# Expert weight prefetch during the routing phase: how the loads are split and where they sit relative to the last output-projection load

A Trainium2 kernel in Tile, reviewed for correctness before it was run.

## The reference

~~~python
import jax
import jax.numpy as jnp
from jax import lax
import numpy as np
D_MODEL = 1024
BATCH = 1
SEQ = 512
DEPTH = 1
N_MEM = 256
EPS = 1e-6
ML_HEADS = 4
ML_QK_DIM = 128
ML_V_DIM = D_MODEL // ML_HEADS
ML_CHUNK = 64
ML_QK_W = ML_HEADS * ML_QK_DIM
ML_V_W = ML_HEADS * ML_V_DIM
FX_HEADS = 8
FX_HEAD_DIM = D_MODEL // FX_HEADS
FX_BLOCK = 128
FX_W = FX_HEADS * FX_HEAD_DIM
XA_HEADS = 4
XA_HEAD_DIM = D_MODEL // XA_HEADS
N_GROUPS = 4
EXPERTS_PER_GROUP = 8
N_EXPERTS = N_GROUPS * EXPERTS_PER_GROUP
TOP_K = 2
D_EXPERT = D_MODEL // 2
IN_SPLITS = (ML_QK_W, ML_QK_W, ML_V_W, ML_V_W, ML_HEADS, ML_HEADS,
             FX_W, FX_W, FX_W, FX_HEADS, D_MODEL, D_MODEL)
D_IN = 2 * ML_QK_W + 2 * ML_V_W + 2 * ML_HEADS + 3 * FX_W + FX_HEADS + 2 * D_MODEL
kernel_name = 'hybrid_mlstm_fox_hmoe_block'
def _rmsnorm(x, g):
    xf = x.astype(jnp.float32)
    y = xf * lax.rsqrt(jnp.mean(xf * xf, axis=-1, keepdims=True) + EPS)
    return (y * g.astype(jnp.float32)).astype(x.dtype)
def _head_rmsnorm(y, g):
    yf = y.astype(jnp.float32)
    return yf * lax.rsqrt(jnp.mean(yf * yf, axis=-1, keepdims=True) + EPS) * g.astype(jnp.float32)
def _split_cols(z, sizes):
    parts, off = [], 0
    for s in sizes:
        parts.append(z[..., off:off + s])
        off += s
    return parts
def _to_chunks(a, n_chunks, chunk):
    b, _, h = a.shape[:3]
    a = a.reshape((b, n_chunks, chunk, h) + a.shape[3:])
    return jnp.moveaxis(a, (1, 3), (0, 2))
def _mlstm(q, k, v, i_pre, log_f):
    B, S, H, dk = q.shape
    dv = v.shape[-1]
    L = ML_CHUNK
    nc = S // L
    f32 = jnp.float32
    q = q.astype(f32)
    k = k.astype(f32) * (dk ** -0.5)
    v = v.astype(f32)
    xs = tuple(_to_chunks(a, nc, L) for a in (q, k, v, i_pre, log_f))
    causal = jnp.tril(jnp.ones((L, L), dtype=bool))
    def step(carry, inp):
        C, n, m = carry
        qc, kc, vc, ic, lfc = inp
        b = jnp.cumsum(lfc, axis=-1)
        log_d = jnp.where(causal, b[..., :, None] - b[..., None, :] + ic[..., None, :], -jnp.inf)
        log_inter = b + m[..., None]
        m_t = jnp.maximum(log_inter, jnp.max(log_d, axis=-1))
        s = jnp.einsum('bhtd,bhsd->bhts', qc, kc) * jnp.exp(log_d - m_t[..., None])
        w_inter = jnp.exp(log_inter - m_t)
        num = (jnp.einsum('bhts,bhsv->bhtv', s, vc)
               + w_inter[..., None] * jnp.einsum('bhvd,bhtd->bhtv', C, qc))
        den = jnp.sum(s, axis=-1) + w_inter * jnp.einsum('bhd,bhtd->bht', n, qc)
        h = num / jnp.maximum(jnp.abs(den), jnp.exp(-m_t))[..., None]
        b_end = b[..., -1]
        log_w = b_end[..., None] - b + ic
        m_new = jnp.maximum(b_end + m, jnp.max(log_w, axis=-1))
        w_s = jnp.exp(log_w - m_new[..., None])
        decay = jnp.exp(b_end + m - m_new)
        C_new = decay[..., None, None] * C + jnp.einsum('bhs,bhsv,bhsd->bhvd', w_s, vc, kc)
        n_new = decay[..., None] * n + jnp.einsum('bhs,bhsd->bhd', w_s, kc)
        return (C_new, n_new, m_new), h
    init = (jnp.zeros((B, H, dv, dk), f32), jnp.zeros((B, H, dk), f32), jnp.zeros((B, H), f32))
    _, hs = lax.scan(step, init, xs)
    return jnp.moveaxis(hs, (0, 2), (1, 3)).reshape(B, S, H, dv)
def _forgetting_attention(q, k, v, log_f):
    B, S, H, d = q.shape
    c = jnp.cumsum(log_f.astype(jnp.float32), axis=1).transpose(0, 2, 1)
    qh = q.transpose(0, 2, 1, 3)
    kh = k.transpose(0, 2, 1, 3)
    vh = v.transpose(0, 2, 1, 3)
    scale = d ** -0.5
    outs = []
    for blk in range(S // FX_BLOCK):
        q0 = blk * FX_BLOCK
        q1 = q0 + FX_BLOCK
        logits = jnp.einsum('bhqd,bhkd->bhqk', qh[:, :, q0:q1], kh[:, :, :q1]).astype(jnp.float32) * scale
        logits = logits + c[:, :, q0:q1, None] - c[:, :, None, :q1]
        mask = (q0 + jnp.arange(FX_BLOCK))[:, None] >= jnp.arange(q1)[None, :]
        p = jax.nn.softmax(jnp.where(mask, logits, -jnp.inf), axis=-1)
        outs.append(jnp.einsum('bhqk,bhkd->bhqd', p.astype(v.dtype), vh[:, :, :q1]))
    o = jnp.concatenate(outs, axis=2)
    return o.transpose(0, 2, 1, 3).reshape(B, S, H * d)
def _cross_attention(h, m, w_xq, w_xkv, w_xo):
    B, S, D = h.shape
    N = m.shape[1]
    q = (h @ w_xq).reshape(B, S, XA_HEADS, XA_HEAD_DIM)
    kv = m @ w_xkv
    k = kv[..., :D].reshape(B, N, XA_HEADS, XA_HEAD_DIM)
    v = kv[..., D:].reshape(B, N, XA_HEADS, XA_HEAD_DIM)
    logits = jnp.einsum('bshd,bnhd->bhsn', q, k).astype(jnp.float32) * (XA_HEAD_DIM ** -0.5)
    p = jax.nn.softmax(logits, axis=-1)
    o = jnp.einsum('bhsn,bnhd->bshd', p.astype(v.dtype), v)
    return o.reshape(B, S, D) @ w_xo
def _hier_moe(h, w_rg, b_rg, w_re, b_re, w_gate, w_up, w_down):
    B, S, D = h.shape
    f32 = jnp.float32
    t = h.reshape(B * S, D)
    g_logits = (t @ w_rg).astype(f32) + b_rg.astype(f32)
    g_prob = jax.nn.softmax(g_logits, axis=-1)
    g_idx = jnp.argmax(g_logits, axis=-1)
    g_onehot = jax.nn.one_hot(g_idx, N_GROUPS, dtype=f32)
    g_p = jnp.sum(g_prob * g_onehot, axis=-1, keepdims=True)
    e_logits = ((t @ w_re).astype(f32) + b_re.astype(f32)).reshape(-1, N_GROUPS, EXPERTS_PER_GROUP)
    e_sel = jnp.einsum('tge,tg->te', e_logits, g_onehot)
    top_v, top_i = lax.top_k(e_sel, TOP_K)
    top_w = jax.nn.softmax(top_v, axis=-1) * g_p
    expert_id = g_idx[:, None] * EXPERTS_PER_GROUP + top_i
    combine = jnp.sum(jax.nn.one_hot(expert_id, N_EXPERTS, dtype=f32) * top_w[..., None], axis=1)
    y = jnp.zeros((B * S, D), f32)
    for e in range(N_EXPERTS):
        he = jax.nn.silu(t @ w_gate[e]) * (t @ w_up[e])
        y = y + combine[:, e:e + 1] * (he @ w_down[e]).astype(f32)
    return y.astype(h.dtype).reshape(B, S, D)
def setup_inputs(seed: int = 0) -> dict:
    key = jax.random.key(seed)
    ks = jax.random.split(key, 32)
    f32 = jnp.float32
    L = DEPTH
    def nrm(k, shape, scale):
        return jax.random.normal(k, shape, f32) * scale
    def gain(k, shape):
        return 1.0 + 0.05 * jax.random.normal(k, shape, f32)
    return {
        'x': nrm(ks[0], (BATCH, SEQ, D_MODEL), 1.0),
        'mem': nrm(ks[1], (BATCH, N_MEM, D_MODEL), 1.0),
        'g_mix': gain(ks[2], (L, D_MODEL)),
        'w_in': nrm(ks[3], (L, D_MODEL, D_IN), D_MODEL ** -0.5),
        'b_ml_i': nrm(ks[4], (L, ML_HEADS), 0.1),
        'b_ml_f': jnp.linspace(3.0, 6.0, ML_HEADS, dtype=f32) + nrm(ks[5], (L, ML_HEADS), 0.1),
        'b_fx_f': jnp.linspace(1.0, 5.0, FX_HEADS, dtype=f32) + nrm(ks[6], (L, FX_HEADS), 0.1),
        'b_gate_ml': nrm(ks[7], (L, D_MODEL), 0.02),
        'b_gate_fx': nrm(ks[8], (L, D_MODEL), 0.02),
        'g_ml_head': gain(ks[9], (L, ML_V_W)),
        'w_proj_ml': nrm(ks[10], (L, ML_V_W, D_MODEL), ML_V_W ** -0.5),
        'w_proj_fx': nrm(ks[11], (L, FX_W, D_MODEL), FX_W ** -0.5),
        'w_out': nrm(ks[12], (L, D_MODEL, D_MODEL), D_MODEL ** -0.5),
        'g_xq': gain(ks[13], (L, D_MODEL)),
        'g_xmem': gain(ks[14], (L, D_MODEL)),
        'w_xq': nrm(ks[15], (L, D_MODEL, D_MODEL), D_MODEL ** -0.5),
        'w_xkv': nrm(ks[16], (L, D_MODEL, 2 * D_MODEL), D_MODEL ** -0.5),
        'w_xo': nrm(ks[17], (L, D_MODEL, D_MODEL), D_MODEL ** -0.5),
        'g_moe': gain(ks[18], (L, D_MODEL)),
        'w_rg': nrm(ks[19], (L, D_MODEL, N_GROUPS), D_MODEL ** -0.5),
        'b_rg': nrm(ks[20], (L, N_GROUPS), 0.01),
        'w_re': nrm(ks[21], (L, D_MODEL, N_EXPERTS), D_MODEL ** -0.5),
        'b_re': nrm(ks[22], (L, N_EXPERTS), 0.01),
        'w_gate': nrm(ks[23], (L, N_EXPERTS, D_MODEL, D_EXPERT), D_MODEL ** -0.5),
        'w_up': nrm(ks[24], (L, N_EXPERTS, D_MODEL, D_EXPERT), D_MODEL ** -0.5),
        'w_down': nrm(ks[25], (L, N_EXPERTS, D_EXPERT, D_MODEL), D_EXPERT ** -0.5),
        'g_final': gain(ks[26], (D_MODEL,)),
    }
def reference(x, mem, g_mix, w_in, b_ml_i, b_ml_f, b_fx_f, b_gate_ml, b_gate_fx, g_ml_head,
              w_proj_ml, w_proj_fx, w_out, g_xq, g_xmem, w_xq, w_xkv, w_xo, g_moe,
              w_rg, b_rg, w_re, b_re, w_gate, w_up, w_down, g_final):
    B, S, _ = x.shape
    f32 = jnp.float32
    for l in range(DEPTH):
        h = _rmsnorm(x, g_mix[l])
        (ml_q, ml_k, ml_v, ml_o, ml_i, ml_f,
         fx_q, fx_k, fx_v, fx_f, gt_ml, gt_fx) = _split_cols(h @ w_in[l], IN_SPLITS)
        y_ml = _mlstm(ml_q.reshape(B, S, ML_HEADS, ML_QK_DIM),
                      ml_k.reshape(B, S, ML_HEADS, ML_QK_DIM),
                      ml_v.reshape(B, S, ML_HEADS, ML_V_DIM),
                      ml_i.astype(f32) + b_ml_i[l].astype(f32),
                      jax.nn.log_sigmoid(ml_f.astype(f32) + b_ml_f[l].astype(f32)))
        y_ml = _head_rmsnorm(y_ml, g_ml_head[l].reshape(ML_HEADS, ML_V_DIM))
        y_ml = y_ml.reshape(B, S, ML_V_W).astype(x.dtype) * jax.nn.sigmoid(ml_o)
        y_fx = _forgetting_attention(fx_q.reshape(B, S, FX_HEADS, FX_HEAD_DIM),
                                     fx_k.reshape(B, S, FX_HEADS, FX_HEAD_DIM),
                                     fx_v.reshape(B, S, FX_HEADS, FX_HEAD_DIM),
                                     jax.nn.log_sigmoid(fx_f.astype(f32) + b_fx_f[l].astype(f32)))
        merged = (jax.nn.sigmoid(gt_ml + b_gate_ml[l]) * (y_ml @ w_proj_ml[l])
                  + jax.nn.sigmoid(gt_fx + b_gate_fx[l]) * (y_fx @ w_proj_fx[l]))
        x = x + merged @ w_out[l]
        x = x + _cross_attention(_rmsnorm(x, g_xq[l]), _rmsnorm(mem, g_xmem[l]),
                                 w_xq[l], w_xkv[l], w_xo[l])
        x = x + _hier_moe(_rmsnorm(x, g_moe[l]), w_rg[l], b_rg[l], w_re[l], b_re[l],
                          w_gate[l], w_up[l], w_down[l])
    return _rmsnorm(x, g_final)
_drawn_inputs = setup_inputs
def setup_inputs(seed=0):
    import zlib
    import numpy as np
    out = dict(_drawn_inputs(seed))
    spreads = {}
    factors = {'b_ml_i': 64.0,
     'b_gate_ml': 5.953,
     'b_gate_fx': 6.421,
     'g_xq': 3.392,
     'g_xmem': 4.158,
     'b_rg': 39.07,
     'b_re': 34.312,
     'g_moe': 3.833}
    for name, (base, spread) in spreads.items():
        noise = np.random.default_rng([zlib.crc32(name.encode()), seed]).standard_normal(out[name].shape)
        drawn = base * np.exp(spread * noise) if base else spread * noise
        out[name] = jnp.asarray(drawn.astype(out[name].dtype))
    for name, factor in factors.items():
        out[name] = (out[name] * factor).astype(out[name].dtype)
    return out
~~~

## The kernel before

This version deadlocked:

~~~text
DeadlockException: Deadlock detected!
Tile mw_7732 (needed by I-7733, InstDMACopy from kernel.py::804) is waiting for a slot of tag 'mw' (without tag= or offset=, a tile's tag is its name) of pool 'mraw' (bufs=10); all of that tag's slots are held by mw_7221, mw_7223, mw_7225, mw_7227, mw_7229, mw_7231, mw_7233, mw_7235, mw_7237, rsc_7276.
Tile wh_7347 (needed by I-7349, InstActivation from kernel.py::99) is waiting for a slot of tag 'wh' (without tag= or offset=, a tile's tag is its name) of pool 'wp' (bufs=2); all of that tag's slots are held by mwh_7239, mwh_7241.
If the tiles on a line above must be live at the same time, raise bufs= for their tag or give some of them another tag.
  line 1111, in kernel: with tile.TileContext(nc, schedule_with_timeline_sim=True) as tc, ExitStack() as ctx:
~~~

Parts that the change does not touch are left out, as marked.

~~~python
from contextlib import ExitStack
import numpy as np
import concourse.bass as bass
import concourse.tile as tile
from concourse import bacc, bass_utils, mybir
from concourse.masks import make_identity
F32 = mybir.dt.float32
F32R = mybir.dt.float32r
BF = mybir.dt.bfloat16
F16 = mybir.dt.float16
I32 = mybir.dt.int32
U32 = mybir.dt.uint32
AF = mybir.ActivationFunctionType
OP = mybir.AluOpType
AX = mybir.AxisListType
PSUM = bass.MemoryType.PSUM
P = 128
T = 512
NB = T // P
D = 1024
KB = D // P
EPS = 1e-6
XS = 1024.0
FAR = 1.0e6
BIG = 1.0e30
ML_H, ML_DK, ML_DV = 4, 128, 256
FX_H, FX_D = 8, 128
XA_H, XA_D = 4, 256
N_MEM = 256
NG, EPG, NE = 4, 8, 32
DE = 512
CAP = 64
NPAIR = NE // 2
MAXOV = 16
NRAW = 10
RING = "m m m m m m m m m h l r r m".split()
NAHEAD = 11
ROUT = ("a0 a1 t00 a2 t01 l00 a3 t02 l01 b0 t03 l02 v b1 l03 b2 b3 e s0 s1 w0 t10 s2 s3 w1 r0 t11 l10 w2 r1 t20 l11 X0 "
        "w3 r2 t21 l20 g0 X1 r3 t22 l21 g1 C0 t23 l22 l23 K0 g2 g3 C1 X2 K1 X3 G0 G1")
NR = 8 + NE
C_MLQ, C_MLK, C_MLV, C_MLO = 0, 512, 1024, 2048
C_FXQ, C_FXK, C_FXV = 3080, 4104, 5128
C_GML, C_GFX = 6160, 7184
class Ctx:
    pass
def emit(ctx, tc, a):
    nc = tc.nc
    V, S, G, TE, SP = nc.vector, nc.scalar, nc.gpsimd, nc.tensor, nc.sync
    consts = ctx.enter_context(tc.tile_pool(name="consts", bufs=1))
    dram = ctx.enter_context(tc.tile_pool(name="dram", bufs=1, space=bass.MemoryType.DRAM))
    accp = ctx.enter_context(tc.tile_pool(name="accp", bufs=4, space=PSUM))
    attp = ctx.enter_context(tc.tile_pool(name="attp", bufs=2, space=PSUM))
    small = ctx.enter_context(tc.tile_pool(name="small", bufs=8))
    def acc():
        return accp.tile([P, 512], F32, name="acc", tag="acc")
    def pss():
        return attp.tile([P, 512], F32, name="pss", tag="s")
    def pso():
        return attp.tile([P, 512], F32, name="pso", tag="o")
    def left(name, bufs=1):
        return tc.tile_pool(name=name, bufs=bufs, side="left", reuse_waits="tile")
    def right(name, bufs=1):
        return tc.tile_pool(name=name, bufs=bufs, side="right", reuse_waits="tile")
    ident = consts.tile([P, P], F32, name="ident")
    make_identity(nc, ident)
    colsv = consts.tile([P, 40], F32, name="colsv")
    gbias = consts.tile([36, 1], F32, name="gbias")
    hb = consts.tile([P, 16], F32, name="hb")
    mhalf = consts.tile([P, 1], F32, name="mhalf")
    V.memset(mhalf, -0.5)
    zc = consts.tile([P, P], F32, name="zc")
    V.memset(zc, 0.0)
    onec = consts.tile([P, 8], F32, name="onec")
    V.memset(onec, 1.0)
    def rpow(v, n=1, p=P):
        r = small.tile([P, n], F32, name="rpow", tag="rpow")
# ... lines 77 to 84 left out
    def load_w(src, k0, nk, c0, n):
# ... lines 86 to 89 left out
        raw = pool.tile([P, 1024], F32, name="wraw", tag="wraw", bufs=nb)
        SP.dma_start(raw.rearrange("p (j n) -> p j n", j=nk),
                     src[k0 * P:(k0 + nk) * P, c0:c0 + n].rearrange("(j p) n -> p j n", p=P))
        if i == 2:
            h = wx[1].tile([P, 1024], F32R, name="wh", tag="wraw", bufs=3)
            l = wx[1].tile([P, 1024], F32R, name="wl", tag="wraw", bufs=3)
        else:
            h = wp.tile([P, 1024], F32R, name="wh", tag="wh", bufs=2)
            l = wp.tile([P, 1024], F32R, name="wl", tag="wl", bufs=2)
# ... lines 99 to 118 left out
    class Rows:
        def __init__(self, src, c0, hh, hl, nb, evac):
            self.a = src, c0, hh, hl, nb, evac
            self.ps = [acc() for _ in range(nb // 2)]
        def load(self, k0):
            return load_w(self.a[0], k0, 4, self.a[1], 256)
        def block(self, k0, w, tb):
# ... lines 126 to 133 left out
        def half(self, k0):
            w = self.load(k0)
            for tb in range(self.a[4]):
                yield from self.block(k0, w, tb)
# ... lines 138 to 140 left out
        def loads(self):
            self.ws = [self.load(k0) for k0 in (0, 4)]
        def of_block(self, tb):
            for h in range(2):
# ... lines 145 to 158 left out
    def rstd_of(src, pool, n=D):
        junk = pool.tile([P, n], F32, name="junk", tag="junk")
        ss = small.tile([P, 1], F32, name="ss", tag="ss")
        S.activation(junk, src, AF.Square, accum_out=ss)
        v = small.tile([P, 1], F32, name="vv", tag="vv")
        V.tensor_scalar(v, ss, 1.0 / n, EPS, op0=OP.mult, op1=OP.add)
        return rpow(v)
    def bcast_vec(pool, src, name, q=G):
        t = pool.tile([P, D], F32, name=name, tag=name)
        q.dma_start(t, src.to_broadcast([P, D]))
        return t
    def norm_t(src, gb, pool, hh, hl, tb):
        r = rstd_of(src, pool)
        xn = pool.tile([P, D], F32, name="xn", tag="xn")
# ... lines 173 to 184 left out
    hH = rp.tile([P, KB, T], F32R, name="hH")
    hL = rp.tile([P, KB, T], F32R, name="hL")
    hhk = [hH[:, k] for k in range(KB)]
    hlk = [hL[:, k] for k in range(KB)]
    wg_h = consts.tile([P, KB, 36], F32R, name="wg_h")
    wg_l = consts.tile([P, KB, 36], F32R, name="wg_l")
    with left("px") as px:
        xts = []
        for tb in range(NB):
            xts.append(px.tile([P, D], F32, name="xt", tag="xt", bufs=4))
# ... lines 195 to 199 left out
        wgr = px.tile([P, KB, 36], F32, name="wgr")
# ... lines 201 to 210 left out
    acol = consts.tile([P, NB, ML_H], F32, name="acol")
    fcol = consts.tile([P, NB, ML_H], F32, name="fcol")
    rows_d = dram.tile([12, T], F32, name="rows_d")
    def gates():
        with left("pg") as pg:
# ... lines 216 to 218 left out
            z = pg.tile([36, T], F32, name="z")
            S.activation(z[0:12], ps[0:12], AF.Identity, bias=gbias[0:12, 0:1])
            S.activation(z[32:36], ps[32:36], AF.Identity, bias=gbias[32:36, 0:1])
            e = pg.tile([12, T], F32, name="e")
# ... lines 223 to 226 left out
            ar = pg.tile([4, T], F32, name="ar")
            V.tensor_copy(ar, z[32:36])
            V.memset(z, 0.0)
            cs = pg.tile([12, T], F32, name="cs")
            V.tensor_tensor_scan(cs, e, z[0:12], 0.0, OP.add, OP.add)
            V.tensor_sub(ar, ar, cs[0:4])
            mr = pg.tile([4, T], F32, name="mr")
            V.tensor_tensor_scan(mr, ar, ar, 0.0, OP.max, OP.max)
            fr = pg.tile([4, T], F32, name="fr")
# ... lines 236 to 242 left out
    def ytile():
        return (yp.tile([P, T], F32R, name="yh", tag="yh"), yp.tile([P, T], F32R, name="yl", tag="yl"))
    s_at = ExitStack()
    at = s_at.enter_context(left("at"))
    PT = [(at.tile([P, 13, P], F32R, name=f"pth{i}"), at.tile([P, 13, P], F32R, name=f"ptl{i}"))
# ... lines 248 to 255 left out
    def qk_evac(store, scale=None):
        def f(c, ps):
            h = at.tile([P, T], F32R, name="qkh", tag="qkh" + store[0], bufs=3)
            l = at.tile([P, T], F32R, name="qkl", tag="qkl" + store[0], bufs=3)
# ... lines 260 to 262 left out
    def bc_row(i):
        t = at.tile([P, T], F32, name="bc", tag="bc", bufs=2)
# ... lines 265 to 270 left out
    def ml_proj(hp):
# ... lines 272 to 275 left out
        for i in range(2):
            hd = 2 * hp + i
            vh = at.tile([P, NB, 258], F32R, name="vh", tag="vh", bufs=2)
            vl = at.tile([P, NB, 258], F32R, name="vl", tag="vl", bufs=2)
# ... lines 280 to 285 left out
            th = ml.tile([P, NB, 256], F32, name="th", tag="th", bufs=2)
# ... lines 287 to 296 left out
    def ml_head(hd, q, k, v, th):
        bc = bc_row(hd)
        ph, pl = ptile()
        for sb in range(NB):
# ... lines 301 to 305 left out
            w = at.tile([P, T], F32, name="w", tag="w", bufs=2)
# ... lines 307 to 315 left out
        for tb in range(NB):
# ... lines 317 to 320 left out
            ad = small.tile([P, 1], F32, name="ad", tag="ad")
# ... lines 322 to 324 left out
            ss = small.tile([P, 1], F32, name="hss", tag="hss")
            junk = ml.tile([P, 256], F32, name="mjunk", tag="mjunk", bufs=1)
            S.activation(junk, o[:, :256], AF.Square, scale=ad[:, 0:1], accum_out=ss)
            vv = small.tile([P, 1], F32, name="hvv", tag="hvv")
            V.tensor_scalar(vv, ss, 1.0 / ML_DV, EPS, op0=OP.mult, op1=OP.add)
            r = rpow(vv)
            sc = small.tile([P, 1], F32, name="hsc", tag="hsc")
            V.tensor_scalar(sc, r, ad[:, 0:1], 0.5, op0=OP.mult, op1=OP.mult)
            y = ml.tile([P, 256], F32, name="yr", tag="yr", bufs=4)
# ... lines 334 to 342 left out
    def fx_proj(hp):
# ... lines 344 to 346 left out
        vh = at.tile([P, NB, 256], F32R, name="fvh", tag="vh", bufs=2)
        vl = at.tile([P, NB, 256], F32R, name="fvl", tag="vl", bufs=2)
# ... lines 349 to 352 left out
    def fx_head(hd, q, k, v, v0):
        bc = bc_row(4 + hd)
        ph, pl = ptile()
        for tb in range(NB):
# ... lines 357 to 361 left out
            w = at.tile([P, T], F32, name="w", tag="w", bufs=2)
# ... lines 363 to 365 left out
            mx = small.tile([P, 1], F32, name="mx", tag="mx")
            V.reduce_max(mx, w[:, :n], axis=AX.X)
            V.tensor_scalar(mx, mx, -1.0, None, op0=OP.mult)
            sm = small.tile([P, 1], F32, name="sm", tag="sm")
# ... lines 370 to 379 left out
            b0 = 4 * sb if sb < 3 else 11
            b1 = 3 * sb + 4
            t0 = min(sb, 2) * P
            mm3(o[:, t0:], v[0][:, sb, v0:v0 + P], v[1][:, sb, v0:v0 + P],
                ph[:, b0:b1], pl[:, b0:b1], sb == 0, sb == NB - 1)
        y_fx[hd] = ytile()
        split(y_fx[hd][0], y_fx[hd][1], o)
    m0 = ml_proj(0)
    m1 = []
    for h in m0:
        ml_head(*h)
    m1 = ml_proj(1)
    for h in m1:
        ml_head(*h)
    s_ml.close()
    ap_ = rs.enter_context(right("ap"))
    A = [ap_.tile([P, T], F32, name=f"A{i}") for i in range(KB)]
    def gate_proj(c, cg, wname, y, bcol, done):
        th = [None, None]
        yh = [y[k][0] for k in range(KB)]
        yl = [y[k][1] for k in range(KB)]
        def eg(i, ps):
            nb = 2 * c + i
            th[i] = ap_.tile([P, T], F32, name="gth", tag="gth", bufs=4)
            S.activation(th[i], ps, AF.Tanh, bias=hb[:, bcol + nb:bcol + nb + 1], scale=0.5)
        def ep(i, ps):
            done(2 * c + i, th[i], ps)
        proj_cols(a["w_in"], cg + c * 256, hhk, hlk, T, eg)
        proj_cols(a[wname], c * 256, yh, yl, T, ep)
    def done_ml(nb, th, ps):
        V.scalar_tensor_tensor(A[nb], th, 1.0, ps, op0=OP.add, op1=OP.mult)
    fx = fx_proj(0)
    for c in range(4):
        gate_proj(c, C_GML, "w_proj_ml", y_ml, 0, done_ml)
    for hp in range(4):
        for h in fx:
            fx_head(*h)
        if hp < 3:
            fx = fx_proj(hp + 1)
    s_at.close()
    x1p = ctx.enter_context(left("x1p"))
    X1a = x1p.tile([P, NB, D], F32, name="x1")
    X1 = [X1a[:, tb] for tb in range(NB)]
    for tb in range(NB):
        SP.dma_start(X1[tb], a["x"][tb * P:(tb + 1) * P, :])
    s_mg = ExitStack()
    mgp = s_mg.enter_context(left("mg"))
    MG = [(mgp.tile([P, T], F32R, name=f"mgh{i}"), mgp.tile([P, T], F32R, name=f"mgl{i}"))
          for i in range(KB)]
    def done_fx(nb, th, ps):
        V.scalar_tensor_tensor(th, th, 1.0, ps, op0=OP.add, op1=OP.mult)
        V.tensor_add(th, th, A[nb])
        split(MG[nb][0], MG[nb][1], th, 0.5)
    for c in range(4):
        gate_proj(c, C_GFX, "w_proj_fx", y_fx, 8, done_fx)
    rs.close()
    r2 = ExitStack()
    kvp = r2.enter_context(right("kv"))
    KT = [(kvp.tile([P, N_MEM], F32R, name=f"kth{i}"), kvp.tile([P, N_MEM], F32R, name=f"ktl{i}"))
          for i in range(KB)]
    VM = (kvp.tile([P, 2, D], F32R, name="vmh"), kvp.tile([P, 2, D], F32R, name="vml"))
    def resid_rows(src, hs, hl_, c):
        def ev(tb, n, ps):
            x = X1a[:, tb:tb + n, c * 256:(c + 1) * 256]
            V.tensor_add(x, x, ps)
        return Rows(src, c * 256, hs, hl_, NB, ev)
    xnp = r2.enter_context(right("xn"))
    XH = xnp.tile([P, KB, T], F32R, name="XH")
    XL = xnp.tile([P, KB, T], F32R, name="XL")
    sm_ = ExitStack()
    mp = sm_.enter_context(right("mem"))
    gxm = bcast_vec(mp, a["g_xmem"], "gxm")
    MH = mp.tile([P, KB, N_MEM], F32R, name="MH")
    ML = mp.tile([P, KB, N_MEM], F32R, name="ML")
    for b in range(2):
        mt = mp.tile([P, D], F32, name="mt", tag="mt", bufs=1)
        SP.dma_start(mt, a["mem"][b * P:(b + 1) * P, :])
        norm_t(mt, gxm, mp, MH, ML, b)
    mh = [MH[:, k] for k in range(KB)]
    mlo = [ML[:, k] for k in range(KB)]
    for c in range(4):
        rw = resid_rows(a["w_out"], [m[0] for m in MG], [m[1] for m in MG], c)
        if c < 3:
            drain(rw.half(0))
            drain(rw.half(4))
            rw.done()
        else:
            rw.loads()
            for tb in range(NB):
                drain(rw.of_block(tb))
    s_mg.close()
    rt_ = router_consts(ctx, nc, a, left, colsv[:, 24:40])
    s_ot = ExitStack()
    otp = s_ot.enter_context(left("ot"))
    OT = [(otp.tile([P, T], F32R, name=f"oth{i}"), otp.tile([P, T], F32R, name=f"otl{i}"))
          for i in range(KB)]
    with right("xq") as xq:
        gxq = bcast_vec(xq, a["g_xq"], "gxq")
        for tb in range(NB):
            norm_t(X1[tb], gxq, xq, XH, XL, tb)
    for c in range(4):
        def ek(i, ps, c=c):
            split(KT[2 * c + i][0], KT[2 * c + i][1], ps)
        proj_cols(a["w_xkv"], c * 256, mh, mlo, N_MEM, ek)
    for c in range(4):
        def ev(b, n, ps, c=c):
            split(VM[0][:, b:b + n, c * 256:(c + 1) * 256], VM[1][:, b:b + n, c * 256:(c + 1) * 256], ps)
        proj_rows(a["w_xkv"], D + c * 256, mh, mlo, 2, ev)
    sm_.close()
    xh = [XH[:, k] for k in range(KB)]
    xl = [XL[:, k] for k in range(KB)]
    oth, otl = [o[0] for o in OT], [o[1] for o in OT]
    sc = XA_D ** -0.5
    with right("xa") as xa, tc.manual_schedule(engines={mybir.EngineType.PE}):
        PTX = [(xa.tile([P, 2, T], F32R, name=f"pxh{i}"), xa.tile([P, 2, T], F32R, name=f"pxl{i}"))
               for i in range(2)]
        def q_proj(hd, qs):
            def eq(i, ps):
                h = xa.tile([P, T], F32R, name="xqh", tag="xqh", bufs=4)
                l = xa.tile([P, T], F32R, name="xql", tag="xql", bufs=4)
                split(h, l, ps)
                qs.append((h, l))
            return proj_cols_g(a["w_xq"], hd * 256, xh, xl, T, eq)
        def xa_head(hd, qs, fill):
            ph, pl = PTX[hd % 2]
            pts = [pso(), pso()]
            ws = {}
            def scores(tb):
                ts = slice(tb * P, (tb + 1) * P)
                s = pss()
                for i in range(2):
                    kt = KT[2 * hd + i]
                    mm3(s[:, :N_MEM], qs[i][0][:, ts], qs[i][1][:, ts], kt[0], kt[1], i == 0, i == 1)
                mx = small.tile([P, 1], F32, name="mx", tag="mx")
                V.reduce_max(mx, s[:, :N_MEM], axis=AX.X)
                V.tensor_scalar(mx, mx, -sc, None, op0=OP.mult)
                sm = small.tile([P, 1], F32, name="sm", tag="sm")
                w = xa.tile([P, N_MEM], F32, name="xw", tag="xw", bufs=3)
                S.activation(w, s[:, :N_MEM], AF.Exp, bias=mx[:, 0:1], scale=sc, accum_out=sm)
                V.reciprocal(sm, sm)
                V.tensor_scalar(w, w, sm[:, 0:1], None, op0=OP.mult)
                ws[tb] = w
            def turn(tb):
                for m in range(2):
                    TE.transpose(pts[m][:, tb * P:(tb + 1) * P], ws[tb][:, m * P:(m + 1) * P], ident)
            scores(0)
            scores(1)
            fill(3)
            turn(0)
            scores(2)
            fill(3)
            turn(1)
            scores(3)
            fill(3)
            turn(2)
            fill(3)
            turn(3)
            for m in range(2):
                split(ph[:, m], pl[:, m], pts[m])
            fill(99)
            for c in range(2):
                o = pss()
                cs = slice(hd * 256 + c * P, hd * 256 + (c + 1) * P)
                for m in range(2):
                    mm3(o, VM[0][:, m, cs], VM[1][:, m, cs], ph[:, m], pl[:, m], m == 0, m == 1)
                split(OT[2 * hd + c][0], OT[2 * hd + c][1], o)
        qs = []
        drain(q_proj(0, qs))
        rows_o = []
        for hd in range(XA_H):
            nq = []
            if hd < XA_H - 1:
                g, per = q_proj(hd + 1, nq), 1
            else:
                def first_halves():
                    for c in range(2):
                        rows_o.append(resid_rows(a["w_xo"], oth, otl, c))
                        yield from rows_o[c].half(0)
                g, per = first_halves(), 2
            def fill(n, g=g, per=per):
                for _ in range(n * per):
                    if next(g, "end") == "end":
                        return
            xa_head(hd, qs, fill)
            qs = nq
        for rw in rows_o:
            drain(rw.half(4))
            rw.done()
    r2.close()
    mraw = ctx.enter_context(right("mraw"))
    wx[:] = [0, s_ot.enter_context(left("wx"))]
    router, experts = moe(ctx, tc, a, X1, dram, small, acc, pss, pso, left, right, ident, rpow, wp, rt_, mraw)
    rw2, rw3 = (resid_rows(a["w_xo"], oth, otl, c) for c in (2, 3))
    with tc.manual_schedule(engines={mybir.EngineType.PE, mybir.EngineType.DVE, mybir.EngineType.Activation}):
        rw2.loads()
        rw3.ws = [rw3.load(0)]
        experts.load(NAHEAD)
        for w in ROUT.split():
            n = [int(x) for x in w[1:]]
            if w[0] in "ab":
                drain(rw2.block(4 * "ab".index(w[0]), rw2.ws["ab".index(w[0])], n[0]))
            elif w == "e":
                rw2.done()
            elif w == "v":
                rw3.ws.append(rw3.load(4))
            elif w[0] == "w":
                drain(rw3.of_block(n[0]))
            else:
                router[w[0]](*n)
    s_ot.close()
    experts.run()
def router_consts(ctx, nc, a, left, gcol):
    V, S, G, TE, SP = nc.vector, nc.scalar, nc.gpsimd, nc.tensor, nc.sync
    c = Ctx()
    rc = c.pool = ctx.enter_context(left("rc"))
    gs2 = rc.tile([P, 2, KB], F32, name="gsc")
    V.tensor_scalar(gs2, gcol.rearrange("p (a j) -> p a j", a=2), 1.0 / XS, None, op0=OP.mult)
    c.gsc = gs2[:, 0]
    c.wr = rc.tile([P, KB, NR], F32, name="wr")
    SP.dma_start(c.wr, a["w_r"])
    V.tensor_mul(c.wr, c.wr, gs2[:, 1, :, None].to_broadcast([P, KB, NR]))
    c.br = rc.tile([P, NR], F32, name="br")
    G.dma_start(c.br, a["b_r"].to_broadcast([P, NR]))
    c.iot = rc.tile([P, T], F32, name="iot")
    G.iota(c.iot, pattern=[[1, T]], base=0, channel_multiplier=0, allow_small_or_imprecise_dtypes=True)
    c.iot64 = rc.tile([P, P], F32, name="iot64")
    G.iota(c.iot64.rearrange("p (a b) -> p a b", a=2), pattern=[[0, 2], [1, 64]], base=0, channel_multiplier=0,
           allow_small_or_imprecise_dtypes=True)
    c.tokn = rc.tile([P, NB], F32, name="tokn")
    G.iota(c.tokn, pattern=[[P, NB]], base=-2 * T, channel_multiplier=1, allow_small_or_imprecise_dtypes=True)
    c.wparts = rc.tile([P, NB, 2, 3], BF, name="wparts")
    c.onesb = rc.tile([P, P], BF, name="onesb")
    V.memset(c.onesb, 1.0)
    c.before = rc.tile([P, P], BF, name="before")
    G.affine_select(c.before, c.onesb, pattern=[[1, P]], compare_op=OP.is_gt, fill=0.0, base=0,
                    channel_multiplier=-1)
    c.Eb = rc.tile([P, NB, 2, NE], BF, name="eb")
    c.Ab = rc.tile([P, NB, NE], BF, name="ab")
    c.rk = rc.tile([P, NB, 2], F32, name="rk")
    c.R = rc.tile([P, NB, 2, P], F16, name="R")
    c.wf = rc.tile([P, NB, 2], F32, name="wf")
    c.gs = rc.tile([P, NB], F32, name="gs")
    c.dv = rc.tile([P, NB], F32, name="dv")
    c.pts = []
    c.code = rc.tile([P, NB, NE], F32, name="code")
    c.G0 = rc.tile([P, NB, P], F16, name="G0")
    c.GA = rc.tile([P, NB, P], F16, name="GA")
    c.tokf = rc.tile([P, NPAIR], F32, name="tokf")
    c.wsl = rc.tile([P, NPAIR], F32, name="wsl")
    return c
def moe(ctx, tc, a, X2, dram, small, acc, pss, pso, left, right, ident, rpow, wp, c, mraw):
    nc = tc.nc
    V, S, G, TE, SP = nc.vector, nc.scalar, nc.gpsimd, nc.tensor, nc.sync
    rc, iot, Eb, Ab, rk, tokf, wsl = c.pool, c.iot, c.Eb, c.Ab, c.rk, c.tokf, c.wsl
    c.XN = mraw.tile([P, 2, NB, D], F16, name="xn16", tag="xn16", bufs=1)
    def hits(out, tmp, code, tb, n=P):
        V.tensor_scalar(tmp[:, tb, :n], iot[:, :n], code[:, 0:1], None, op0=OP.is_equal)
        return V.scalar_tensor_tensor(out[:, tb, :n], iot[:, :n], code[:, 1:2], tmp[:, tb, :n],
                                        op0=OP.is_equal, op1=OP.add).ins
    c.hits = hits
    slots, tTs = [], []
    sq, lgs, m8s, ids = {}, {}, {}, {}
    ss = rc.tile([P, NB, 2], F32, name="ss")
    READY = ((0, 4), (4, 6), (6, 8))
    def turned(stage, tb):
        if not tTs:
            tTs.append(mraw.tile([P, 4, 4, P], F32, name="rsc", tag="mw", bufs=NRAW))
        k0, k1 = READY[stage]
        if stage == 0:
            return tTs[0][:, tb]
        return tTs[0][:, 2 * stage - 2 + tb // 2, tb % 2 * 2:tb % 2 * 2 + 2]
    def turn(stage, tb):
        k0, k1 = READY[stage]
        n = k1 - k0
        pt = pss()
        for j in range(n):
            TE.transpose(pt[:, j * P:(j + 1) * P], X2[tb][:, (k0 + j) * P:(k0 + j + 1) * P], ident)
        ptv = pt[:, :n * P].rearrange("p (j t) -> p j t", j=n)
        if stage == 2:
            V.tensor_copy(turned(stage, tb), ptv)
        else:
            S.activation(turned(stage, tb), ptv, AF.Copy)
    lp = []
    def logits(stage, tb):
        if not lp:
            lp.append(pso())
        k0, k1 = READY[stage]
        for k in range(k0, k1):
            TE.matmul(lp[0][:, tb * NR:(tb + 1) * NR], turned(stage, tb)[:, k - k0], c.wr[:, k],
                      start=k == 0 and tb == 0, stop=k == KB - 1 and tb == NB - 1, skip_group_check=True)
    def squares(tb, cs=slice(0, 6 * P), i=0):
        S.activation(c.XN[:, 0, tb, cs].bitcast(BF), X2[tb][:, cs], AF.Square, accum_out=ss[:, tb, i:i + 1])
    def rstd(tb):
        squares(tb, slice(6 * P, D), 1)
        v = small.tile([P, 1], F32, name="vv", tag="vv")
        V.tensor_scalar(v, ss[:, tb, 0:1], ss[:, tb, 1:2], D * EPS, op0=OP.add, op1=OP.add)
        V.tensor_scalar(v, v, 1.0 / (D * XS * XS), None, op0=OP.mult)
        sq[tb] = rpow(v)
    def parts(tb):
        xh, xl = (c.XN[:, i, tb].rearrange("p (j q) -> p j q", j=KB) for i in range(2))
        xv = X2[tb].rearrange("p (q j) -> p j q", j=KB)
        S.activation(xh, xv, AF.Copy, scale=sq[tb][:, 0:1])
        V.scalar_tensor_tensor(xl, xv, sq[tb][:, 0:1], xh, op0=OP.mult, op1=OP.subtract)
    def scaled(tb):
        h, i = tb // 2, tb % 2
        if i == 0:
            lgs[h] = rc.tile([P, 2, NR], F32, name="lg", tag="lg", bufs=2)
        V.scalar_tensor_tensor(lgs[h][:, i], lp[0][:, tb * NR:(tb + 1) * NR], sq[tb][:, 0:1], c.br,
                               op0=OP.mult, op1=OP.add)
    def choose(h):
        lg, bs = lgs[h], slice(2 * h, 2 * h + 2)
        m8 = m8s[h] = rc.tile([P, 2, 2, 8], F32, name="m8", tag="m8", bufs=2)
        i8 = rc.tile([P, 2, 2, 8], U32, name="i8", tag="i8", bufs=1)
        for i in range(2):
            V.max(m8[:, i, 0], lg[:, i, 0:8])
        for i in range(2):
            V.max_index(i8[:, i, 0], m8[:, i, 0], lg[:, i, 0:8])
        gi = rc.tile([P, 2, 1], F32, name="gi", tag="gi", bufs=1)
        V.tensor_copy(gi, i8[:, :, 0, 0:1])
        oh = rc.tile([P, 2, NG], F32, name="oh", tag="oh", bufs=1)
        V.tensor_tensor(oh, iot[:, None, :NG].to_broadcast([P, 2, NG]), gi.to_broadcast([P, 2, NG]), op=OP.is_equal)
        ex = rc.tile([P, 2, NG, EPG], F32, name="ex", tag="ex", bufs=1)
        V.tensor_mul(ex, lg[:, :, 8:].rearrange("p i (g e) -> p i g e", g=NG),
                     oh[:, :, :, None].to_broadcast([P, 2, NG, EPG]))
        es = rc.tile([P, 2, EPG], F32, name="es", tag="es", bufs=1)
        V.reduce_sum(es, ex.rearrange("p i g e -> p i e g"), axis=AX.X)
        for i in range(2):
            V.max(m8[:, i, 1], es[:, i])
        for i in range(2):
            V.max_index(i8[:, i, 1], m8[:, i, 1], es[:, i])
        idf = ids[h] = rc.tile([P, 2, 2], F32, name="idf", tag="idf", bufs=2)
        V.tensor_copy(idf, i8[:, :, 1, 0:2])
        V.scalar_tensor_tensor(idf, gi.to_broadcast([P, 2, 2]), float(EPG), idf, op0=OP.mult, op1=OP.add)
        V.tensor_tensor(Eb[:, bs], iot[:, None, None, :NE].to_broadcast([P, 2, 2, NE]),
                        idf[:, :, :, None].to_broadcast([P, 2, 2, NE]), op=OP.is_equal)
        V.tensor_add(Ab[:, bs], Eb[:, bs, 0], Eb[:, bs, 1])
    def place(h):
        bs, idf = slice(2 * h, 2 * h + 2), ids[h]
        pr = pso()
        for i in range(2):
            tb = 2 * h + i
            for t2 in range(tb + 1):
                TE.matmul(pr[:, i * NE:(i + 1) * NE], c.before if t2 == tb else c.onesb, Ab[:, t2],
                          start=t2 == 0, stop=t2 == tb)
        jk = rc.tile([P, 2, 2, NE], F32, name="jk", tag="jk", bufs=1)
        V.tensor_mul(jk, Eb[:, bs], pr[:, :2 * NE].rearrange("p (i e) -> p i e", i=2)[:, :, None, :]
                     .to_broadcast([P, 2, 2, NE]))
        V.reduce_sum(rk[:, bs], jk, axis=AX.X)
        cd = rc.tile([P, 2, 2], F32, name="cd", tag="cd", bufs=1)
        V.tensor_scalar(cd, rk[:, bs], CAP - 0.5, FAR, op0=OP.is_gt, op1=OP.mult)
        V.tensor_add(cd, cd, rk[:, bs])
        V.scalar_tensor_tensor(cd, idf, float(CAP), cd, op0=OP.mult, op1=OP.add)
        for tb in (2 * h, 2 * h + 1):
            hits(c.G0, c.GA, cd[:, tb % 2], tb)
    def numbers(h):
        bs = slice(2 * h, 2 * h + 2)
        jk = rc.tile([P, 2, 2, NE], F32, name="jk", tag="jk", bufs=1)
        rf = small.tile([P, 2, 2], F32, name="rf", tag="rf")
        V.tensor_scalar(rf, rk[:, bs], -FAR, None, op0=OP.add)
        V.tensor_mul(jk, Eb[:, bs], rf[:, :, :, None].to_broadcast([P, 2, 2, NE]))
        V.scalar_tensor_tensor(c.code[:, bs], jk[:, :, 0], FAR, jk[:, :, 1], op0=OP.add, op1=OP.add)
        Vj = rc.tile([P, 2, 2, NE], F16, name="Vj", tag="Vj", bufs=1)
        V.tensor_tensor(c.R[:, bs], c.iot64[:, None, None, :].to_broadcast([P, 2, 2, P]),
                        rk[:, bs, :, None].to_broadcast([P, 2, 2, P]), op=OP.is_equal)
        if not slots:
            slots.append(acc())
        for i in range(2):
            tb = 2 * h + i
            V.tensor_scalar(Vj[:, i], Eb[:, tb], c.tokn[:, tb:tb + 1], None, op0=OP.mult)
            for j in range(2):
                TE.matmul(slots[0][:, :NE], c.R[:, tb, j], Vj[:, i, j], start=(tb == 0 and j == 0),
                          stop=(tb == NB - 1 and j == 1))
            ngm = small.tile([P, 2], F32, name="ngm", tag="ngm")
            S.activation(ngm, m8s[h][:, i, :, 0], AF.Copy, scale=-1.0)
            ge = rc.tile([P, NG], F32, name="ge", tag="ge", bufs=1)
            S.activation(ge, lgs[h][:, i, :NG], AF.Exp, bias=ngm[:, 0:1], accum_out=c.gs[:, tb:tb + 1])
            S.activation(c.dv[:, tb:tb + 1], m8s[h][:, i, 1, 1:2], AF.Exp, bias=ngm[:, 1:2])
        if h:
            for i in range(2):
                rw = slice(i * 64, i * 64 + 64)
                V.tensor_scalar(tokf[rw], slots[0][rw, i:NE:2], 2.0 * T, None, op0=OP.add)
    def first(h):
        if not c.pts:
            c.pts += [pss(), pss()]
        for g, pt in enumerate(c.pts):
            for i in range(4):
                for j in range(4):
                    tb, k = 2 * h + i // 2, 4 * g + j
                    TE.matmul(pt[:, j * P:(j + 1) * P], c.XN[:, i % 2, tb, k * P:(k + 1) * P], c.G0[:, tb],
                              start=h + i + j == 0, stop=h == 1 and i + j == 6, skip_group_check=True)
    router = dict(G=first, X=parts, C=choose, K=place, t=turn, l=logits, s=squares, r=rstd, g=scaled)
    c.numbers = numbers
    experts = Experts(ctx, tc, a, X2, dram, small, acc, pss, pso, left, right, ident, rpow, wp, c, mraw)
    return router, experts
class Experts:
    def __init__(self, *args):
        self.args = args
        (self.ctx, self.tc, self.a, _, _, _, _, _, _, _, self.right, _, _, self.wp, _, self.mraw) = args
        self.mr2 = None
        self.got = {}
        self.order = []
        for p in range(NPAIR):
# ... lines 782 to 797 left out
    def piece(self, src, w, h, kind):
        r, n = ((4, DE), (4, DE), (2, D))[w]
        src = src[:, h * r:(h + 1) * r]
        if kind in "mr":
            pool, nb = (self.mraw, NRAW) if kind == "m" else (self.mr2, 2)
            t = pool.tile([P, r, n], F32, name="mw", tag="mw", bufs=nb)
# ... lines 804 to 806 left out
        for i in range(2):
            t = self.wp.tile([P, r // 2, n], F32, name="mw" + kind, tag="w" + kind, bufs=2)
            self.tc.nc.sync.dma_start(t, src[:, i * (r // 2):(i + 1) * (r // 2)])
            rows += [t[:, k] for k in range(r // 2)]
        return rows
    def load(self, n):
        for self.n in range(self.n, min(n, len(self.order))):
            e, w, h = self.order[self.n]
# ... lines 815 to 821 left out
def run_experts(ex, ctx, tc, a, X2, dram, small, acc, pss, pso, left, right, ident, rpow, wp, c, mraw):
    nc = tc.nc
    V, S, G, TE, SP = nc.vector, nc.scalar, nc.gpsimd, nc.tensor, nc.sync
# ... lines 825 to 827 left out
    gfin = sg.tile([P, D], F32, name="gfin")
    G.dma_start(gfin, a["g_final"].to_broadcast([P, D]))
    def weights():
        wpt = c.wparts
        dn = sg.tile([P, NB], F32, name="dn")
# ... lines 833 to 835 left out
        rem = sg.tile([P, NB, 2], F32, name="rem")
# ... lines 837 to 842 left out
        for tb in range(NB):
            for j in range(2):
                Vw = sg.tile([P, 3, NE], BF, name="Vw", tag="Vw", bufs=1)
# ... lines 846 to 855 left out
    def counts():
# ... lines 857 to 859 left out
        cnt = sg.tile([P, NE], F32, name="cnt")
        V.tensor_copy(cnt, pc[:, :NE])
        nt = sg.tile([P, NE], F32, name="nt")
# ... lines 863 to 865 left out
        inc = sg.tile([P, NE], F32, name="inc")
        V.memset(cnt, 0.0)
        V.tensor_tensor_scan(inc, nt, cnt, 0.0, OP.add, OP.add)
        nov = sg.tile([P, 1], I32, name="nov")
        V.tensor_copy(nov, inc[:, NE - 1:NE])
        return nt, inc, nov
    def stationary(G_, g, n=P, pt=None):
        st = sg.tile([P, 4, n], F32, name="st", tag="st", bufs=4)
# ... lines 874 to 882 left out
    def slots_of(p):
        G_ = sg.tile([P, NB, P], F16, name="G", tag="G", bufs=2)
# ... lines 885 to 899 left out
    def act(ps, r):
        gl = sg.tile([P, DE], F32, name="gl", tag="gl", bufs=1)
        ul = sg.tile([P, DE], F32, name="ul", tag="ul", bufs=1)
# ... lines 903 to 905 left out
    def turned(ul, r):
# ... lines 907 to 909 left out
        hT = sg.tile([P, 4, r], F32, name="hT", tag="hT", bufs=1)
# ... lines 911 to 920 left out
    def weigh(o, wcol, k=P):
        yh = wp.tile([P, D], F32R, name="yh", tag="wraw", bufs=3)
        yl = wp.tile([P, D], F32R, name="yl", tag="wraw", bufs=3)
# ... lines 924 to 928 left out
    def places(tokcol, k=P):
        C = sg.tile([P, T], F32R, name="C", tag="C", bufs=2)
# ... lines 931 to 942 left out
    def advance(g, n=99):
        for _ in range(n):
            if g is None or next(g, "end") == "end":
                return
    ex.load(len(ex.order))
    with tc.manual_schedule(engines={mybir.EngineType.PE}):
        with tc.manual_schedule(engines={mybir.EngineType.DVE, mybir.EngineType.Activation}):
# ... lines 950 to 953 left out
        for p in range(NPAIR):
# ... lines 955 to 957 left out
            if p + 1 < NPAIR:
                G_ = slots_of(p + 1)
            C = places(tokf[:, p:p + 1])
# ... lines 961 to 988 left out
        C = before[2]
    o_last = o
    n_ov = nc.values_load(nov[0:1, 0:1], min_val=0, max_val=MAXOV)
    ov_d = dram.tile([2, CAP, MAXOV], F32, name="ov_d")
    with tc.If(n_ov > 0):
        with left("ov") as ov:
            ocode = ov.tile([P, NB, 2], F32, name="ocode")
            base = ov.tile([P, NE], F32, name="base")
            V.tensor_sub(base, inc, nt)
            pv, pv2 = acc(), acc()
            for tb in range(NB):
                for j in range(2):
                    jk = ov.tile([P, NE], F32, name="ojk", tag="ojk", bufs=2)
                    bs = small.tile([P, 1], F32, name="obs", tag="obs")
                    V.scalar_tensor_tensor(jk, base, 1.0, Eb[:, tb, j], op0=OP.mult, op1=OP.mult, accum_out=bs)
                    r1 = rk[:, tb, j:j + 1]
                    q = small.tile([P, 1], F32, name="oq", tag="oq")
# ... lines 1006 to 1008 left out
                    rr = small.tile([P, 1], F32, name="orr", tag="orr")
                    V.scalar_tensor_tensor(rr, q, -float(CAP), r1, op0=OP.mult, op1=OP.add)
                    ok = small.tile([P, 1], F32, name="ook", tag="ook")
                    V.tensor_scalar(ok, q, 0.5, None, op0=OP.is_gt)
                    n1 = small.tile([P, 1], F32, name="on1", tag="on1")
# ... lines 1014 to 1018 left out
                    R = ov.tile([P, P], F16, name="oR", tag="oR", bufs=2)
                    V.tensor_scalar(R, iot64, rr[:, 0:1], None, op0=OP.is_equal)
                    N1 = ov.tile([P, MAXOV], BF, name="oN", tag="oN", bufs=2)
                    V.tensor_scalar(N1, iot[:, :MAXOV], n1[:, 0:1], ok[:, 0:1], op0=OP.is_equal, op1=OP.mult)
                    Vj = ov.tile([P, 4, MAXOV], BF, name="oV", tag="oV", bufs=2)
                    V.tensor_mul(Vj[:, 0:3], N1[:, None, :].to_broadcast([P, 3, MAXOV]),
                                 c.wparts[:, tb, j, :, None].to_broadcast([P, 3, MAXOV]))
                    Tn = ov.tile([P, MAXOV], F16, name="oT", tag="oT", bufs=2)
# ... lines 1027 to 1030 left out
            s5 = ov.tile([P, 4, MAXOV], F32, name="s5")
# ... lines 1032 to 1037 left out
            le = ov.tile([P, MAXOV, NE], BF, name="ole")
            V.tensor_tensor(le, inc[:, None, :].to_broadcast([P, MAXOV, NE]),
                            iot[:, :MAXOV, None].to_broadcast([P, MAXOV, NE]), op=OP.is_le)
            ef = ov.tile([P, MAXOV], F32, name="oef")
            V.reduce_sum(ef, le, axis=AX.X)
            V.tensor_scalar(ef, ef, float(NE - 1), None, op0=OP.min)
            ei = ov.tile([P, MAXOV], I32, name="oei")
            V.tensor_copy(ei, ef)
            with tc.For_i(0, n_ov, 1) as it:
# ... lines 1047 to 1049 left out
                tk = ov.tile([CAP, 2], F32, name="otk", tag="otk", bufs=2)
# ... lines 1051 to 1063 left out
    ss = small.tile([P, NB], F32, name="fss", tag="fss")
    for tb in range(NB):
        advance(cb, 2)
        junk = wp.tile([P, D], F32, name="fj", tag="wh", bufs=2)
        S.activation(junk, X2[tb], AF.Square, accum_out=ss[:, tb:tb + 1])
        v = small.tile([P, 1], F32, name="vv", tag="vv")
# ... lines 1070 to 1073 left out
_NAMES = ["x", "mem", "g_mix", "w_in", "w_gates", "gbias", "vecs", "w_proj_ml", "w_proj_fx",
          "w_out", "g_xq", "g_xmem", "w_xq", "w_xkv", "w_xo", "w_r", "b_r", "w_gate", "w_up",
          "w_down", "g_final"]
def kernel(x, mem, g_mix, w_in, b_ml_i, b_ml_f, b_fx_f, b_gate_ml, b_gate_fx, g_ml_head, w_proj_ml,
# ... lines 1078 to 1107 left out
    for n in _NAMES:
        aps[n] = nc.dram_tensor(n, arrs[n].shape, F32, kind="ExternalInput").ap()
    aps["out"] = nc.dram_tensor("out", (T, D), F32, kind="ExternalOutput").ap()
# ... lines 1111 to 1115 left out
~~~

## The change

While the last columns of the cross-attention output projection and the router run, the kernel prefetches the first eleven expert weight pieces so that the expert phase starts with weights on chip. The nine pieces that go to the `mraw` ring are requested at the start of the phase. The two pieces that borrow the `wh` and `wl` slots of the projection weights are requested after the fourth projection load, so the projection takes those slots first and the experts inherit them.

~~~diff
--- before.py
+++ after.py
@@ -572,17 +572,18 @@
     rw2, rw3 = (resid_rows(a["w_xo"], oth, otl, c) for c in (2, 3))
     with tc.manual_schedule(engines={mybir.EngineType.PE, mybir.EngineType.DVE, mybir.EngineType.Activation}):
         rw2.loads()
         rw3.ws = [rw3.load(0)]
-        experts.load(NAHEAD)
+        experts.load(9)
         for w in ROUT.split():
             n = [int(x) for x in w[1:]]
             if w[0] in "ab":
                 drain(rw2.block(4 * "ab".index(w[0]), rw2.ws["ab".index(w[0])], n[0]))
             elif w == "e":
                 rw2.done()
             elif w == "v":
                 rw3.ws.append(rw3.load(4))
+                experts.load(NAHEAD)
             elif w[0] == "w":
                 drain(rw3.of_block(n[0]))
             else:
                 router[w[0]](*n)
~~~

## The check

The check is the build for the chip, then a run in the instruction-level simulator with its race detector on. The run must end, and the outputs must be finite and agree with the reference within bounds. The ways it can end:

A. it passes
B. a data race: two accesses to the same memory (SBUF, PSUM or DRAM) that nothing orders, a PSUM bank conflict among them
C. a semaphore race: a wait that different increments can meet, or an increment or clear that is not ordered with a wait and can change what the wait sees
D. deadlock or hang: instructions wait on each other for ever, whether the build finds the cycle, the simulator stops, or the run times out
E. NaN or inf turns up in an output or on the way
F. wrong values: finite, but they differ from the reference by more than the check allows
G. a read of memory that was never written or still holds another tile's data, or an access out of bounds
H. the build refuses the kernel: no space, an operand or instruction that the hardware rules do not allow, or a check of the builder such as low-precision accumulation
I. the chip stops the program with an error

## The review, before the run

**Slots of `wh` and `wl` (two each), the highest risk.** Tiles of one tag are first written in code order.

- The old order on `wh` was rw2 k0=0, rw2 k0=4, two `mwh`, then `rw3.load(4)`. The `mwh` tiles are only read in `experts.run()`, so `w0` waited on work that comes after it in PE order. The message agrees: both slots were held by `mwh_7239` and `mwh_7241`.
- `rw3.load(0)` is outside this chain, because the `i == 2` branch puts it in `wx[1]`. The message shows the fourth load in `wp`.
- The new order is wh1 (rw2, k0=0), wh2 (rw2, k0=4), wh3 (`rw3.load(4)`), mwh1, mwh2.
- wh1 is last read in `a3`. `ROUT` has `a3` before `v`, so wh3 gets its slot without needing anything later.
- wh2 is last read in `b3`, whose PE predecessors need no ACT result from `v` or later. mwh1 follows it.
- wh3 is last read in `w3`, and mwh2 follows it.
- `wl` runs the same way. The late pieces are DMAs on SP, which is not a manually scheduled engine, so their wait blocks nothing in PE, DVE or ACT order.

**Ring split.** `RING` starts with nine `m`, then `h`, `l`, `r`, `r`, `m`. `experts.load(9)` therefore asks for exactly the nine `m` pieces, and `load(NAHEAD)` adds pieces 9 and 10, the `h` and the `l`. Nothing of kind `r` is touched while `mr2` is None.

**Slots of `mw` (10).** Nine pieces plus `rsc` fill the tag. `rsc` is first written at `t00` and last read at `l23`. The next `m`, piece 13, is requested only in `run_experts`, so it waits for `l23`, which now arrives. The first line of the old message was a consequence of the `wh` wait.

**Resuming `load`, the place that deserves the least trust.** `for self.n in range(self.n, min(n, len(self.order)))` leaves `self.n` at the last index unless a hidden line advances it. There are now three calls instead of two.
- If nothing advances it, piece 8 is fetched again. With a keyed store this wastes a DMA: the orphaned tile has no reader and frees its slot. Appended rows would give wrong values.
- The method was already called twice and takes a running limit, so an advance is very likely in the hidden lines.

**Order inside `ROUT`.** Data dependencies point backwards in program order on PE, DVE and ACT, so only slots could close a cycle.
- `acc`: rw2 and rw3 hold two each, four of four. `slots` takes its `acc` later, in `numbers`.
- `s`: the transposes rotate through two slots with evacuation in order. `first` takes both after `t23`.
- `o`: `lp` holds one until `g3`. `place` uses the other and frees it at `jk`.
- `lg`, `m8` and `idf` have two slots for two halves. The visible `rpow` allocation keeps at most three live of eight.

**Data readiness.** Stage 1 transposes read columns 512 to 767, finished at `e`. Stage 2 reads columns 768 to 1023, and `t20` follows `w2`. `r0` follows `w1`, so evacuation in pairs of blocks is also safe. Stage 1 and 2 reuse of `rsc` comes after `l00` to `l03`, and Tile orders the overwrite.

**PSUM bits.** `logits` starts only at `k == 0 and tb == 0`, and `first` only at `h + i + j == 0`. Per the Trainium skill's PSUM page, a start clears the written bits of the whole bank, so one start with later columns overwriting is right.

**Numerics and space.** No arithmetic, shape, pool or dtype changes. `sq` carries XS times the inverse norm and `gs2` divides by XS, so the scale cancels. The `mwh` tile, [P, 2, 512] F32, is 4 KiB per partition, like `wh`.

**Expert phase.** Each ring tag is filled in `order`. If PE consumes in that order, a waiting piece depends only on earlier ones. The hidden lines, and the fact that the previous build stopped before scheduling this phase, leave some risk.

Chances: A 0.81, B 0.01, C 0.01, D 0.09, E 0.01, F 0.04, G 0.01, H 0.01, I 0.01.

Forecast: A.

## The result

The version gave wrong values.

~~~text
output 0 (1, 512, 1024): relative error 5.884e-01 (under 2e-2 is asked for); farthest at (0, 496, 982): 2.927461862564087 for -2.777796506881714
~~~

## The repair

A later version passed the same check. Against the failing version:

~~~diff
--- before.py
+++ after.py
@@ -29,20 +29,20 @@
 N_MEM = 256
 NG, EPG, NE = 4, 8, 32
 DE = 512
 CAP = 64
 NPAIR = NE // 2
 MAXOV = 16
 NRAW = 10
 RING = "m m m m m m m m m h l r r m".split()
 NAHEAD = 11
-ROUT = ("a0 a1 t00 a2 t01 l00 a3 t02 l01 b0 t03 l02 v b1 l03 b2 b3 e s0 s1 w0 t10 s2 s3 w1 r0 t11 l10 w2 r1 t20 l11 X0 "
-        "w3 r2 t21 l20 g0 X1 r3 t22 l21 g1 C0 t23 l22 l23 K0 g2 g3 C1 X2 K1 X3 G0 G1")
+ROUT = ("a0 a1 t00 a2 t01 l00 a3 t02 l01 b0 t03 l02 v b1 l03 b2 b3 e s0 s1 w0 t10 t11 s2 w1 l10 l11 t12 t13 s3 r0 w2 l12 "
+        "l13 r1 t20 X0 w3 r2 t21 l20 g0 X1 r3 t22 l21 g1 C0 t23 l22 l23 K0 g2 g3 C1 X2 K1 X3 G0 G1")
 NR = 8 + NE
 C_MLQ, C_MLK, C_MLV, C_MLO = 0, 512, 1024, 2048
 C_FXQ, C_FXK, C_FXV = 3080, 4104, 5128
 C_GML, C_GFX = 6160, 7184
 class Ctx:
     pass
 def emit(ctx, tc, a):
     nc = tc.nc
     V, S, G, TE, SP = nc.vector, nc.scalar, nc.gpsimd, nc.tensor, nc.sync
~~~

## Why

**The fault.** The string `ROUT` leaves out half of the second stage of the router logits. A letter followed by two digits calls `turn(stage, tb)` or `logits(stage, tb)`, through `router[w[0]](*n)`. `READY = ((0, 4), (4, 6), (6, 8))` gives the feature blocks of each stage, so stage 1 covers `k` 4 and 5, features 512 to 767.

Counting the words of the failing string:

- Stage 0: `t00` to `t03`, `l00` to `l03`, all four token blocks.
- Stage 1: `t10 t11`, `l10 l11`, token blocks 0 and 1 only.
- Stage 2: `t20` to `t23`, `l20` to `l23`, all four token blocks.

The words `t12`, `t13`, `l12` and `l13` do not occur. The full sum needs 4 token blocks times 8 feature blocks, 32 matmuls into `lp[0]`. The list issues 16 + 4 + 8 = 28.

**How it becomes wrong values.** For token blocks 2 and 3, tokens 256 to 511, each logit sums six of its eight feature blocks. A quarter of the dot product is missing.

Nothing in the kernel notices. The columns of `lp[0]` for those blocks are opened by stage 0 and extended by stage 2, so they are written and finite. The unwritten transposes are never read, because the matmuls that would read them are missing too. `scaled` then multiplies the short sum by the full `sq[tb]` and adds `c.br`.

`choose` takes the group and the two experts from these logits, and `numbers` takes the softmax terms from them. Tokens 256 to 511 therefore get wrong weights and, where the order of the logits changes, wrong experts. The farthest element, at token 496, lies in block 3 (496 // 128 = 3), one of the two short blocks.

**The diff under review did not cause it.** `ROUT` is the same in the version that deadlocked. That version never ran, so the gap in the list could not show. Splitting `experts.load` let the build finish and the run end, and so exposed it.

**The repair.** It changes only the two lines of `ROUT`. The words that cure the fault are `t12`, `t13`, `l12` and `l13`; with them all 32 matmuls are issued. This is a cure and not a silencing, since the missing terms are now computed.

Their places are sound. All four come after `e`, which completes columns 512 to 767. In `turned`, stage 1 of blocks 2 and 3 reuses index 1 of `rsc`, which stage 0 of block 1 filled, and `l01` has read that long before `t12`.

The same lines also move `t11`, `l10`, `l11`, `s3` and `r0`. By the code these moves are not needed for the values: `r0` still follows `w1`, and `X0` still follows `r0`. The split of `experts.load` stays as it was.

**What is not settled.** No run shows the four words added without the moves. No run prints the logits or the chosen experts, so the share of the 5.884e-01 due to switched experts as against wrong weights is not known.

## On a chip

Yes: a chip would issue the same 28 matmuls and route tokens 256 to 511 on incomplete logits, with no error raised. This rests on the code, since `ROUT` decides which instructions exist; no chip run is shown.

## The review in hindsight

The review missed the fault and gave F only 0.04, for another reason. Under data readiness it says "Stage 1 transposes read columns 512 to 767, finished at `e`". That checks when the transposes run and assumes that all of them are there. The words were never counted per stage and token block. Writing `t` and `l` as a table of three stages by four blocks would have shown two empty cells in each.

The PSUM paragraph went through `start` for `logits` but did not count the matmuls of a group, where 28 stand for 32.

"No arithmetic, shape, pool or dtype changes" was used to close the numerics. The version before had deadlocked in the build, so no run shown had tested its unchanged lines for values. The check of the XS scale was right but beside the point.

The reading of the `wh` and `wl` chain fits the result: the build finished and the run ended. The place named as least trusted, the resuming of `load`, proved harmless to the values: the repaired version keeps the calls and passes.

## What to carry to other kernels

When a schedule is written as a list of words, tabulate it: every stage against every block, each pair present exactly once, and the matmuls per accumulation group counted against the full contraction. A missing later step of an accumulation can leave finite, written PSUM and raise no error, so that in a run a difference from the reference is the sign of it. When a change clears a deadlock that stopped the build, treat the unchanged code as unrun and check its values too.
